# A change to a kernel

A Trainium2 kernel in raw Bass. Each change is traced through the code before it is run; then its result is given, and at the end why.

## The inputs

From the reference program:

~~~python
D_MODEL = 1024
BATCH = 1
SEQ = 1024
DEPTH = 1
CHUNK = 64
CONV_WIDTH = 3
CONV_DIM = D_MODEL // 2
CONV_GROUPS = 8
RET_HEADS = 4
RET_DIM = D_MODEL - CONV_DIM
RET_HEAD_DIM = RET_DIM // RET_HEADS
MIX_DIM = CONV_DIM + RET_DIM
IN_DIM = 3 * CONV_DIM + 4 * RET_DIM
D_FF = 4 * D_MODEL
ROPE_BASE = 10000.0
DECAY_OFFSET = 5.0
EPS = 1e-6
N_MOD = 6
A_HEADS = 8
A_HEAD_DIM = 64
A_WIDTH = A_HEADS * A_HEAD_DIM
IDX_HEADS = 4
IDX_DIM = 64
TOPK_MAX = 256
B_HEADS = 8
B_NOPE_DIM = 64
B_ROPE_DIM = 32
B_QK_DIM = B_NOPE_DIM + B_ROPE_DIM
B_V_DIM = 64
B_WIDTH = B_HEADS * B_V_DIM
Q_LORA = 256
KV_LORA = 128
ROPE_THETA = 10000.0
REL_BUCKETS = 32
REL_MAX_DIST = 128
N_BRANCHES = 2
D_FF_2 = 4 * D_MODEL
Q_BLOCK = 128
NEG_INF = -1e30
IN_SIZES = (A_WIDTH, A_HEAD_DIM, A_HEAD_DIM, IDX_HEADS * IDX_DIM, IDX_DIM, IDX_HEADS,
            Q_LORA, KV_LORA, B_ROPE_DIM, N_BRANCHES * D_MODEL)
D_IN = sum(IN_SIZES)
_drawn_inputs = setup_inputs
def setup_inputs(seed=0):
    out = dict(first_inputs(seed))
    for name, value in second_inputs(seed + 1).items():
        if name != "x":
            out[name + "_2"] = value
    return out
def setup_inputs(seed=0):
    import zlib
    import numpy as np
    out = dict(_drawn_inputs(seed))
    spreads = {}
    factors = {'b_ada': 2.948,
     'g_post_mix': 2.99,
     'g_pre_mlp': 3.041,
     'g_post_mlp': 3.231,
     'attn_norm_g_2': 6.442,
     'b_gate_2': 8.0,
     'q_latent_norm_g_2': 8.0,
     'kv_latent_norm_g_2': 8.0,
     'mlp_norm_g_2': 9.009,
     'final_norm_g_2': 7.423}
    for name, (base, spread) in spreads.items():
        noise = np.random.default_rng([zlib.crc32(name.encode()), seed]).standard_normal(out[name].shape)
        drawn = base * np.exp(spread * noise) if base else spread * noise
        out[name] = __import__('jax').numpy.asarray(drawn.astype(out[name].dtype))
    for name, factor in factors.items():
        out[name] = (out[name] * factor).astype(out[name].dtype)
    return out
~~~

## The kernel

This version passes the check below. Parts that the changes do not touch are left out, as marked.

~~~python
from contextlib import ExitStack
import numpy as np
import concourse.bass as bass
from concourse import mybir
F32 = mybir.dt.float32
F32R = mybir.dt.float32r
BF16 = mybir.dt.bfloat16
I32 = mybir.dt.int32
ALU = mybir.AluOpType
ACT = mybir.ActivationFunctionType
AX = mybir.AxisListType.X
P = 128
S = 1024
D = 1024
KC = D // P
NB = S // P
HALF = 512
DFF = 4 * D
EPS = 1e-6
RET_HEADS, RET_DIM, CHUNK = 4, 128, 64
CONV = 4
A_HEADS, A_DIM = 8, 64
IDX_HEADS, TOPK = 4, 256
B_HEADS, B_NOPE, B_ROPE, B_QK, B_V = 8, 64, 32, 96, 64
BUCKETS = 32
QT = P // A_HEADS
STEPQ = P // BUCKETS
# ... lines 28 to 57 left out
    half = RET_DIM // 2
# ... lines 59 to 99 left out
def build(nc, x, positions, w_ada, w_in, w_out, w_fc1, w_fc2, positions_2, w_in_2, w_uq_2, w_ukv_2,
          w_branch_a_2, w_branch_b_2, w_out_2, w_ff1_2, w_ff2_2, rel_bias_2, vec, const, out):
    ctx = ExitStack()
    with ctx:
        def sem(name):
            return ctx.enter_context(nc.semaphore(name))
# ... lines 106 to 116 left out
        RAW = [place(f"RAW{j}", 1024) for j in range(2)]
        WHI = [place(f"WHI{j}", 1024, F32R) for j in range(2)]
        WLO = [place(f"WLO{j}", 1024, F32R) for j in range(2)]
        H0 = taken[0]
        H = place("H", KC * S, F32R)
        L0 = taken[0]
        L = place("L", KC * S, F32R)
        K0 = taken[0]
# ... lines 125 to 127 left out
        Y = place("Y", KC * S)
        X0 = taken[0]
        X = place("X", KC * S)
        IDN = place("IDN", P)
        SC = place("SC", 16)
# ... lines 133 to 137 left out
        SS = place("SS", 8)
        RS = place("RS", 8)
        SILC = place("SILC", 8)
        ZERO = place("ZERO", 8)
        SSQ = place("SSQ", 8)
        DLT = place("DLT", 8)
        KDEC = place("KDEC", 8)
        assert Y0 % S == 0 and taken[0] <= arena_words - 16, taken[0]
        def region(name, start, words, dt=F32):
            return place(name, words, dt, at=start)
        def chunk(t, k, n=1, rows=slice(0, P)):
            return t[rows, k * S:(k + n) * S]
        XT = region("XT", Y0, 8192)
        ADA = [region(f"ADA{j}", K0 + 1024 * j, S) for j in range(4)]
        ADA_FIRST = [region(f"ADA_FIRST{j}", H0 + S * j if j < 8 else K0 + S * (j - 8), S) for j in range(12)]
# ... lines 153 to 163 left out
        ACC = region("ACC", K0 + 11264, S)
# ... lines 165 to 168 left out
        FH = region("FH", K0, 4 * S, F32R)
        FL = region("FL", K0 + 4096, 4 * S, F32R)
        def half_buffers(name, e, at):
            return [region(f"{name}{j}_{e}", K0 + 1024 * (at + j) + HALF * e, HALF) for j in range(2)]
        YQS, YACCS = [[half_buffers(name, e, 2 * n) for e in range(2)] for n, name in enumerate(["YQ", "YACC"])]
        N32S = [half_buffers("N32A", e, 4) + half_buffers("N32B", e, 6) for e in range(2)]
        BEHIND = [K0 + 11264 + HALF * i for i in range(4)]
        XACC = region("XACC", BEHIND[0], HALF)
        NT = [region(f"NT{j}", BEHIND[1 + j], HALF) for j in range(3)]
        RL = [region(f"RL{j}", K0 + 8192 + 1024 * j, S) for j in range(2)]
# ... lines 179 to 197 left out
        RBS = [region(f"RBS{j}", K0 + 12288 + 256 * j, 256) for j in range(2)]
# ... lines 199 to 208 left out
        WUQ = region("WUQ", K0 + 10240, 2 * S)
        WUKV = region("WUKV", K0 + 12288, S)
# ... lines 211 to 217 left out
        AQH = region("AQH", K0 + 8192, 4 * S, F32R)
# ... lines 219 to 229 left out
        YA = region("YA", K0 + 8192, 4 * S)
# ... lines 231 to 234 left out
        GB = [region(f"GB{j}", K0 + 2048 * j, 2 * S) for j in range(4)]
        MT = region("MT", K0 + 8192, 2 * S)
        A2H = region("A2H", K0, 8 * S, F32R)
        A2L = region("A2L", Y0, 8 * S, F32R)
# ... lines 239 to 245 stand in the diff
        def bank(b, n=1, rows=slice(0, P)):
            return PS[rows, b * HALF:(b + n) * HALF]
        xs = nc.dram_tensor("x_scratch", [P, KC * S], F32).ap()
        gs = nc.dram_tensor("gate_scratch", [16, P, S], F32).ap()
# ... lines 250 to 253 left out
        s_raw = [sem(f"raw_in{j}") for j in range(2)]
# ... lines 255 to 263 left out
        s_w = sem("weight_split")
        s_mm = sem("product_done")
        s_eva = sem("psum_read_by_act")
        s_evv = sem("psum_read_by_dve")
# ... lines 268 to 274 left out
        s_sq = sem("squares")
        s_acc = sem("squares_added")
        s_ss = sem("row_sums_of_squares")
        s_std = sem("root_of_mean_square")
        s_rs = sem("reciprocal_root")
        s_bc = sem("reciprocal_root_spread")
# ... lines 281 to 287 left out
        s_h32 = sem("normed_scaled")
        s_hi = sem("activation_high_part")
        s_lo = sem("activation_low_part")
# ... lines 291 to 318 left out
        s_aqh, s_khh, s_kparts = sem("query_high_parts"), sem("shared_keys_high_part"), sem("shared_keys_low_part")
        s_aq2 = sem("last_queries_moved")
        s_c4, s_aq, s_tpd = sem("tables_in"), sem("queries_moved"), sem("tables_ready")
        s_qk2 = sem("queries_and_mask_copied")
# ... lines 323 to 329 stand in the diff
        block = ctx.enter_context(nc.Block())
        ident = IDN[:, :]
        ones = SC[:, 0:1]
        eps = SC[:, 1:2]
# ... lines 334 to 336 left out
        def vcol(name, k):
            n = VCOL[name] + k
            return VEC[:, n:n + 1]
        def w_tile(w, r0, kc, c0, nc_):
            return w[r0:r0 + kc * P, c0:c0 + nc_].rearrange("(k p) n -> p k n", p=P)
        def k_n(t, kc, n):
            return t[:, 0:kc * n].rearrange("p (k n) -> p k n", k=kc)
# ... lines 344 to 360 left out
        def reads(w):
            who = OWNER[w]
            return (s_eva if who == "act" else s_evv), sum(OWNER[v] == who for v in range(w + 1))
        def w_bank(w):
            return 4 * (w % 2)
        GROUPS = DFF // 512
# ... lines 367 to 372 left out
        HEAD, TAIL = 2, 2
        BLOCKS1 = [(g, e) for e in range(2) for g in range(HEAD)]
        BLOCKS2 = [(g, e) for e in range(2) for g in range(GROUPS - TAIL, GROUPS)]
        def later(m, groups, per_group):
            n = 4 * groups
            return Counts(m.w + per_group * groups, m.act + n, m.dve + n, m.f32 + n, m.hi + n, m.lo + n, m.nlo)
# ... lines 379 to 381 left out
        M1B = after_halves(M1, HEAD)
# ... lines 383 to 388 left out
        def added(n):
            return s_acc, max(n + 1 - KC, 0)
# ... lines 391 to 409 left out
        MLP2 = OUT0 + 8
        for w in range(Z0, BR0):
            OWNER[w] = "act"
        for w in range(BR0, MLP2):
            OWNER[w] = "dve"
        DMAS = {Z0 + Z_OPEN: 2, Z0 + Z_ROPE: 4}
        def loads(w):
            return sum(DMAS.get(v, 1) for v in range(w % 2, w + 1, 2))
# ... lines 418 to 425 stand in the diff
        INDEX_SLOTS = [{2: (0, 1), 4: (2, 3), 6: (4, 5), 7: (6, 7)},
                       {2: (8, 9), 3: (10, 11), 4: (12, 13, 14), 5: (15, 16, 17), 6: (18, 19, 20), 7: (21, 22, 23)}]
        X_STORED = 16 + 16 * KC
        def y_side(q):
# ... lines 430 to 446 left out
        def _(sp):
# ... lines 448 to 499 left out
            sp.dma_start(X[:, :], xs).then_inc(s_xr, 16)
            for h in range(4, 16):
                load_w(W_OUT0 + h, w_tile(w_out, 0, KC, (h % 8) * P, P), KC, P)
            def mlp_loads(m, up, down, halved=False):
                down_v = down.rearrange("(g k p) n -> g p k n", k=4, p=P)
                def group(g, w0):
                    for i in range(8):
                        w = 8 * g + (w0 + i)
                        sp.wait_ge(s_w, w - 1)
                        if i < 4:
                            src = up.rearrange("(k p) n -> p k n", p=P)[:, :, bass.ds(512 * g + i * P, P)]
                            dst = k_n(RAW[i % 2], KC, P)
                        else:
                            src = down_v[bass.ds(g, 1), :, :, 256 * (i - 4):256 * (i - 3)].rearrange("o p k n -> (o p) k n")
# ... lines 514 to 521 stand in the diff
                    with sp.Fori(HEAD, GROUPS - TAIL) as g:
                        group(g, m.w)
                    for n, (g, _) in enumerate(BLOCKS2):
                        group(g, M1T.w + 8 * (n - g))
            mlp_loads(M1B, w_fc1, w_fc2, True)
            for i, (kind, c0, _) in enumerate(Z_TILES):
                w = Z0 + i
                sp.wait_ge(s_w, w - 1)
                dst = k_n(RAW[w % 2], KC, P)
# ... lines 531 to 536 left out
                for to, c, n in pieces:
                    sp.dma_start(dst[:, :, to:to + n], w_tile(w_in_2, 0, KC, c, n)).then_inc(s_raw[w % 2], 16)
                if i == 4:
                    sp.wait_ge(s_lo, M1E.lo)
# ... lines 541 to 561 left out
            def load_branch(m):
                w = BR0 + m
                sp.wait_ge(s_w, w - 1)
                src = w_branch_b_2 if m % 2 else w_branch_a_2
# ... lines 566 to 575 left out
            for dst, name in ((SEL, "sel"), (REACHED, "reach")):
                c, n = CONST_AT[name]
                sp.dma_start(dst[:, :], const[:, c:c + n]).then_inc(s_c4, 16)
# ... lines 579 to 581 left out
            def load_gates(m):
                if m >= 4:
                    sp.wait_ge(s_evv, GATED0 + m - 3)
# ... lines 585 to 591 left out
            for i in range(8):
                w = OUT0 + i
                if i == 2:
                    sp.wait_ge(s_lo, Z_LO + KC)
                    sp.wait_ge(s_xs, X_STORED)
                    sp.dma_start(X[:, :], xs).then_inc(s_xr, 16)
                sp.wait_ge(s_w, w - 1)
# ... lines 599 to 605 stand in the diff
        @block.gpsimd
        def _(pool):
            def split(j, w, loads, n=1024, free=True):
                pool.wait_ge(s_raw[j], 16 * loads)
                if free:
                    pool.wait_ge(s_mm, w - 1)
                nc.gpsimd.tensor_add(WHI[j][:, 0:n], RAW[j][:, 0:n], ZERO[:, 0:1].to_broadcast([P, n])).then_inc(s_whi, 1)
                pool.wait_ge(s_whi, w + 1)
                nc.gpsimd.tensor_sub(WLO[j][:, 0:n], RAW[j][:, 0:n], WHI[j][:, 0:n].bitcast(F32)).then_inc(s_w, 1)
            nc.gpsimd.memset(ZERO[:, :], 0.0).then_inc(s_zero, 1)
# ... lines 616 to 618 left out
            def low_part(w):
                pool.wait_ge(s_whi, w + 1)
                nc.gpsimd.tensor_sub(WLO[w % 2][:, :], RAW[w % 2][:, :], WHI[w % 2][:, :].bitcast(F32)).then_inc(s_w, 1)
# ... lines 622 to 645 left out
            def mlp_splits(m, start, stop):
                with pool.Fori(start, stop) as g:
                    for i in range(8):
                        split(i % 2, 8 * g + (m.w + i), 4 * g + loads(m.w + i))
# ... lines 650 to 673 left out
            for w in range(BR0, MLP2):
                split(w % 2, w, loads(w))
                if w == BR0 + 1:
                    pool.wait_ge(s_tpd, 1)
                    for c in range(4):
                        hi = chunk(AQH, c)
                        nc.gpsimd.tensor_add(hi, chunk(AQP, c), ZERO[:, 0:1].to_broadcast([P, S])).then_inc(s_aqh, 1)
                    pool.wait_ge(s_aqh, 4)
                    for tiles, i0, i1, moved in ((48, 0, 48, s_aq), (64, 48, 64, s_aq2)):
# ... lines 683 to 688 left out
                        pool.wait_ge(s_lg, tiles)
                        if tiles == 48:
# ... lines 691 to 695 left out
                        to = QS[:, :].rearrange("p (i e n) -> p i e n", e=2, n=16)[:, 4 * i0:4 * i1]
                        for e in range(2):
                            nc.gpsimd.tensor_sub(to[64:P, :, e, :], piece(AQP, e), piece(AQH, e).bitcast(F32)).then_inc(moved, 1)
                        for e in range(2):
# ... lines 700 to 706 stand in the diff
            def transpose(dst, src, n=P):
                return nc.tensor.transpose(dst, src, ident[0:n, 0:n])
            def product(w, first_of=None, ready=None):
                pe.wait_ge(s_w, w + 1)
                if w >= 2:
                    pe.wait_ge(*reads(w - 2))
                hi, lo = k_n(WHI[w % 2], KC, P), k_n(WLO[w % 2], KC, P)
                b = w_bank(w)
                for k in range(KC):
                    if first_of is not None:
# ... lines 717 to 723 left out
                last.then_inc(s_mm, 1)
            def sums(r, acc, b):
                for t in range(NB):
                    last = mm(bank(b)[:, t:t + 1], acc[:, t * P:(t + 1) * P], ones, start=True, stop=True)
                last.then_inc(s_ss, 1)
            def spread(r, b):
                pe.wait_ge(s_rs, r + 1)
                for t in range(NB):
                    last = mm(bank(b, 2)[:, t * P:(t + 1) * P], RS[:, t:t + 1].to_broadcast([P, P]), ident,
                              start=True, stop=True)
                last.then_inc(s_bc, 1)
# ... lines 735 to 764 left out
            def ada(g):
                pe.wait_ge(s_msum, KC * g)
                for i in range(8):
                    last = mm(bank(6)[:, 8 * g + i:8 * g + i + 1], MSUM[0 if g < 2 else 1 + g % 2][:, i * P:(i + 1) * P],
                              ones, start=True, stop=True)
# ... lines 770 to 775 left out
            def opening_pair():
# ... lines 777 to 780 left out
                for k, j in order:
                    pe.wait_ge(s_nlo, k + 1)
                    hi, lo = k_n(WHI[j], KC, P), k_n(WLO[j], KC, P)
# ... lines 784 to 848 left out
            def chain_sums(q, stage):
                e = q % 2
                acc = YACCS[y_side(q)][e] if stage == 0 else XACC
# ... lines 852 to 855 left out
            def chain_spread(q, stage):
                e = q % 2
                pe.wait_ge(c_rs, 2 * q + stage + 1)
                for t in range(4):
                    last = mm(bank(2 + stage)[:, t * P:(t + 1) * P], RS[:, 4 * e + t:4 * e + t + 1].to_broadcast([P, P]),
                              ident, start=True, stop=True)
# ... lines 862 to 877 left out
            def half_up(w, e, acts, ready=None, q=None, p=None):
                pe.wait_ge(s_w, w + 1)
                pe.wait_ge(*reads(w - 2))
                hi, lo = k_n(WHI[w % 2], KC, P), k_n(WLO[w % 2], KC, P)
# ... lines 882 to 890 left out
            def half_down(w, e, hidden, lows=None, q=None, p=None):
                pe.wait_ge(s_w, w + 1)
                pe.wait_ge(*reads(w - 2))
                hi, lo = k_n(WHI[w % 2], 4, 256), k_n(WLO[w % 2], 4, 256)
                for k in range(4):
                    if lows is not None:
                        pe.wait_ge(s_lo, lows + k + 1)
                    for c in range(2):
                        if q is not None:
                            chain_products(q, p, 2 * k + c)
                        for n, (wt, a) in enumerate(((hi, hidden[0]), (hi, hidden[1]), (lo, hidden[0]))):
                            last = mm(bank(w_bank(w) + c), wt[:, k, c * P:(c + 1) * P], half(a, k, e),
                                      start=(k == 0 and n == 0), stop=(k == 3 and n == 2))
                last.then_inc(s_mm, 1)
            def chain_ready(q):
                return lambda k: pe.wait_ge(*((c_lop, 4 * q + k + 1) if k < 4 else (c_lod, 4 * q + k - 3)))
            for h in range(16):
                half_up(W_OUT0 + h, h // 8, (H, L), (lambda k: pe.wait_ge(s_lo, k + 1)) if h == 0 else None,
                        0 if h >= 8 else None, h - 8)
            def mlp_products(m, acts, hidden, first_of, between=None):
                (act_hi, act_lo), (hid_hi, hid_lo) = acts, hidden
# ... lines 912 to 919 stand in the diff
                            if not first:
                                pe.wait_ge(s_evv, 4 * g + (m.dve + i - 1))
                        elif i < 6:
                            pe.wait_ge(s_eva, 4 * g + (m.act + i - 1))
                        else:
                            pe.wait_ge(s_evv, 4 * g + (m.dve + i - 5))
                        b = 4 * (i % 2)
                        if i < 4:
                            hi, lo = k_n(WHI[i % 2], KC, P), k_n(WLO[i % 2], KC, P)
                            for k in range(KC):
                                if first and i == 0:
                                    pe.wait_ge(first_of[0], first_of[1] + k + 1)
                                for n, (wt, a) in enumerate(((hi, act_hi), (hi, act_lo), (lo, act_hi))):
                                    for t in range(2):
                                        last = mm(bank(b + t), wt[:, k, :], a[:, k * S + t * HALF:k * S + (t + 1) * HALF],
                                                  start=(k == 0 and n == 0), stop=(k == KC - 1 and n == 2))
                        else:
                            hi, lo = k_n(WHI[i % 2], 4, 256), k_n(WLO[i % 2], 4, 256)
                            for k in range(4):
                                if i == 4:
                                    pe.wait_ge(s_lo, 4 * g + (m.lo + k + 1))
                                for c in range(2):
                                    for n, (wt, a) in enumerate(((hi, hid_hi), (hi, hid_lo), (lo, hid_hi))):
                                        for t in range(2):
                                            last = mm(bank(b + 2 * c + t), wt[:, k, c * P:(c + 1) * P],
                                                      a[:, k * S + t * HALF:k * S + (t + 1) * HALF],
                                                      start=(k == 0 and n == 0), stop=(k == 3 and n == 2))
                        last.then_inc(s_mm, 1)
                        if first and between is not None and i in between:
# ... lines 949 to 956 stand in the diff
            def half_blocks(m, blocks, q):
                for n, (g, e) in enumerate(blocks):
                    for i in range(8):
                        t = 8 * n + i
                        p = t - 16 * (q % 2 == 0)
                        chain = q if 0 <= p < 16 else None
                        if i < 4:
                            ready = chain_ready(q - 1 + e) if i == 0 and n % 2 == 0 and m is M1 else None
                            half_up(m.w + t, e, (H, L), ready, chain, p)
                        else:
                            half_down(m.w + t, e, (FH, FL), m.lo + 4 * n if i == 4 else None, chain, p)
# ... lines 968 to 970 left out
            def index_weights():
                pe.wait_ge(*reads(Z0 + Z_INDEX - 3))
# ... lines 973 to 1014 left out
            def between(i, k):
# ... lines 1016 to 1030 left out
            for u in range(UPS):
# ... lines 1032 to 1039 left out
                if u < 8:
                    at = (512, 768, 640, 896)[u] if u < ROPE_UPS else P * (u - ROPE_UPS)
                    for k in range(2):
                        wt = WUQ[:, k * S + at:k * S + at + P]
# ... lines 1044 to 1046 left out
                elif u < 12:
                    wt = WUKV[:, P * (u - 8):P * (u - 7)]
                    for t in range(2):
                        last = mm(b[:, t * HALF:(t + 1) * HALF], wt, CKVB[:, t * HALF:(t + 1) * HALF], start=True, stop=True)
                elif u < 16:
                    wt = WUKV[:, HALF:]
# ... lines 1053 to 1059 left out
            def logits(n):
                b = ATT[n][0]
                w = att_width(n)
                dst = bank(2 * (n % 2), 2)
# ... lines 1064 to 1144 left out
            def wide(w, a0, first_of):
                pe.wait_ge(s_w, w + 1)
                pe.wait_ge(*reads(w - 2))
                hi, lo = k_n(WHI[w % 2], 4, 256), k_n(WLO[w % 2], 4, 256)
                for k in range(4):
                    if first_of is not None:
                        pe.wait_ge(s_lo, first_of + k + 1)
                    for c in range(2):
                        for n, (wt, a) in enumerate(((hi, H), (hi, L), (lo, H))):
                            for t in range(2):
                                last = mm(bank(w_bank(w) + 2 * c + t), wt[:, k, c * P:(c + 1) * P],
                                          a[:, (a0 + k) * S + t * HALF:(a0 + k) * S + (t + 1) * HALF],
                                          start=(k == 0 and n == 0), stop=(k == 3 and n == 2))
                last.then_inc(s_mm, 1)
            pe.wait_ge(s_pte, 128)
            for m in range(8):
                wide(BR0 + m, 4 * (m % 2), Z_LO + 4 * (m % 2) if m < 2 else None)
            for i in range(8):
                product(OUT0 + i, (s_lo, Z_LO + KC) if i == 0 else None)
            def root_sums():
# ... lines 1165 to 1187 stand in the diff
            def copy_out(w, dst, fn=ACT.Copy, **kw):
                act.wait_ge(s_mm, w + 1)
                return A(dst, bank(w_bank(w), 2), fn, **kw).then_inc(s_eva, 1)
            def root(r, b, n=D):
                act.wait_ge(s_ss, r)
                act.wait_ge(s_rs, r)
                A(SS[:, :], bank(b)[:, 0:NB], ACT.Sqrt, bias=eps, scale=1.0 / n).then_inc(s_std, 1)
            act.wait_ge(s_vt, 1)
            A(VEC[:, 0:NVA + NVB], bank(7)[:, 0:NVA + NVB], ACT.Copy).then_inc(s_vec, 1)
# ... lines 1197 to 1201 left out
            for b in range(NB + 1):
                if b < NB:
# ... lines 1204 to 1207 left out
                    A(SQ[b % 2][:, :], XT[:, b * D:(b + 1) * D], ACT.Square, accum_out=SSQ[:, b:b + 1]).then_inc(s_xsq, 1)
# ... lines 1209 to 1253 left out
            def square(n, src):
                act.wait_ge(*added(n - 2))
                A(sq_buffer(n)[:, :], src, ACT.Square).then_inc(s_sq, 1)
# ... lines 1257 to 1273 left out
            def chain_high(q, k):
# ... lines 1275 to 1278 left out
                else:
                    src = NT[k % 3][:, :] if k < 4 else full
# ... lines 1281 to 1348 left out
                def group(g, first):
                    for i in range(4):
                        act.wait_ge(s_mm, 8 * g + (m.w + i + 1))
                        if not (first and i < 2):
                            act.wait_ge(s_h32, 4 * g + (m.f32 + i - 1))
                        A(RL[i % 2][:, :], bank(4 * (i % 2), 2), ACT.Relu).then_inc(s_eva, 1)
                        act.wait_ge(s_eva, 4 * g + (m.act + i + 1))
                        A(chunk(hid_hi, i), RL[i % 2][:, :], ACT.Square).then_inc(s_hi, 1)
                        if first and between is not None and i in between:
                            between[i]()
# ... lines 1359 to 1458 left out
            for u in range(ROPE_UPS, UPS):
                act.wait_ge(s_up, u + 1)
                b = bank(2 * (u % 4), 2)
                if u < 8:
                    h, scale = 2 * (u - ROPE_UPS), float(B_QK) ** -0.5
# ... lines 1464 to 1540 left out
            for k in range(KC):
                A(chunk(H, k), chunk(YA, k) if k < 4 else chunk(YB, k - 4), ACT.Copy).then_inc(s_hi, 1)
            act.wait_ge(s_mm, OUT0)
            for k in range(KC):
                act.wait_ge(s_evv, reads(BR0 + 2 * (k // 2) + 1)[1])
                A(chunk(H, k), chunk(Y, k), ACT.Copy).then_inc(s_hi, 1)
            for i in range(8):
                act.wait_ge(*reads(OUT0 + i))
                square(KC + i, chunk(X, i))
                A(chunk(A2H, i), chunk(X, i), ACT.Copy, scale=vcol("mlp_norm_g_2", i)).then_inc(s_hi, 1)
# ... lines 1551 to 1568 stand in the diff
            own = [0]
            def link(ins):
                own[0] += 1
                ins.then_inc(s_dve, 1)
                dve.wait_ge(s_dve, own[0])
            def recip(r):
                dve.wait_ge(s_std, r + 1)
                V.reciprocal(RS[:, :], SS[:, :]).then_inc(s_rs, 1)
            def low(src, k, first):
                dve.wait_ge(s_hi, first + k + 1)
                V.tensor_sub(chunk(L, k), src, chunk(H, k).bitcast(F32)).then_inc(s_lo, 1)
# ... lines 1580 to 1590 left out
            def add_square(n):
                dve.wait_ge(s_sq, n + 1 - KC)
                dve.wait_ge(*added(n - 1))
                if n % KC == 0:
                    V.tensor_copy(ACC[:, :], sq_buffer(n)[:, :]).then_inc(s_acc, 1)
                else:
                    V.tensor_add(ACC[:, :], ACC[:, :], sq_buffer(n)[:, :]).then_inc(s_acc, 1)
            def weigh(n):
                g, k = n // KC + 1, n % KC
                if n < ADA_EARLY:
                    dve.wait_ge(s_ada_first[2 * k % 12], 16 * (2 * k // 12 + 1))
                    src = ADA_FIRST[2 * k % 12][:, :]
                else:
                    dve.wait_ge(s_ada_in[n % 4], 16 * ((n - ADA_EARLY) // 4 + 1))
                    src = ADA[n % 4][:, :]
# ... lines 1606 to 1658 left out
            def rotate(w, dst, scale, done):
                src = bank(w_bank(w), 2)
                dve.wait_ge(s_mm, w + 1)
                V.scalar_tensor_tensor(R_T[:, :], src, scale, ROT_C[:, :], ALU.mult, ALU.mult).then_inc(s_rt, 1)
                for lo in (0, 64):
                    hi = 64 - lo
                    ins = V.scalar_tensor_tensor(R_T2[lo:lo + 64, :], src[hi:hi + 64, :], scale,
# ... lines 1666 to 1686 left out
            for w, (kind, h, _) in enumerate(W_IN):
# ... lines 1688 to 1713 left out
                elif kind == "g":
# ... lines 1715 to 1719 left out
                    for t in range(1, NB - 1):
                        ins = V.scalar_tensor_tensor(R_ST[:, t * P:(t + 1) * P], R_ST[:, (t - 1) * P:t * P],
# ... lines 1722 to 1797 left out
            def chain_shifted(q, k):
                src, to = (NT[k % 3][:, :], N32S[x_side(q)][k][:, :]) if k < 4 else (bank(6 + k % 2), bank(6 + k % 2))
                dve.wait_ge(c_nm, KC * q + k + 1)
                V.tensor_scalar(to, src, MODA[:, 16 + k:17 + k], MOD[:, 24 + k:25 + k], ALU.mult, ALU.add).then_inc(c_ts, 1)
            def chain_low(q, k):
                to, hi = half(L, k, q % 2), half(H, k, q % 2).bitcast(F32)
# ... lines 1804 to 1829 left out
            def half_sum(m, n, c, first=False):
                e, w = n // 2, m.w + 8 * n + 4 + c
                dst = chunk(Y, 2 * c, 2).rearrange("p (c s) -> p c s", c=2)[:, :, e * HALF:(e + 1) * HALF]
                src = bank(w_bank(w), 2).rearrange("p (c s) -> p c s", c=2)
# ... lines 1834 to 1901 left out
            def plain_block(m, n, first=False, squares=None):
# ... lines 1903 to 1905 left out
                plain_sums(m, n, first, squares)
            def plain_sums(m, n, first=False, squares=None):
                for c in range(4):
                    half_sum(m, n, c, first)
                    if squares is not None and c:
                        branch_square(squares + 2 * c - 2)
                        branch_square(squares + 2 * c - 1)
                if squares is not None:
                    branch_square(squares + 6)
                    branch_square(squares + 7)
            chain_long(1, M1, 0, True)
# ... lines 1917 to 1923 stand in the diff
                        if not (first and i == 0):
                            dve.wait_ge(s_lo, 4 * g + (m.lo + i))
                        V.tensor_tensor(FT[:, :], RL[i % 2][:, :], RL[i % 2][:, :], ALU.mult).then_inc(s_h32, 1)
                        dve.wait_ge(s_h32, 4 * g + (m.f32 + i + 1))
                        dve.wait_ge(s_hi, 4 * g + (m.hi + i + 1))
# ... lines 1929 to 1958 stand in the diff
            plain_sums(M1T, 3, squares=24)
            chain_recip(3, 0)
            chain_steps(3, 0, 9)
            chain_recip(3, 1)
# ... lines 1963 to 1967 left out
            link(V.tensor_copy(GST[0][:, :], T2S[:, :].bitcast(I32)))
# ... lines 1969 to 1972 left out
            V.tensor_scalar(T2C[:, :], GST[1][:, :], 1.0, None, ALU.add).then_inc(s_sin2, 1)
# ... lines 1974 to 2052 left out
            scale = float(B_QK) ** -0.5
# ... lines 2054 to 2071 left out
            def attended_scaled(g):
                dve.wait_ge(s_rbc, g + 1)
                src, inverse = bank(6 + g % 2)[:, 0:2 * P], RBS[g % 2]
# ... lines 2075 to 2077 left out
                else:
# ... lines 2079 to 2081 left out
                    for r in range(2):
                        rows = slice(64 * r, 64 * r + 64)
                        heads = lambda t: t.rearrange("p (j e c t) -> p j e c t", e=2, c=4, t=STEPQ)
                        for e in range(2):
                            dst = YA[64 * e:64 * e + 64, :].rearrange("p (c b j t) -> p b j c t", c=4, b=NB, t=STEPQ)
# ... lines 2087 to 2130 left out
            for m in range(8):
                w = BR0 + m
                dve.wait_ge(s_mm, w + 1)
                dve.wait_ge(s_g[m % 4], 16 * (m // 4 + 1))
                dst = chunk(Y, 2 * (m // 2), 2)
                psum = bank(w_bank(w), 4)
                if m % 2 == 0:
                    V.tensor_mul(dst, psum, GB[m % 4][:, :]).then_inc(s_evv, 1)
                else:
                    link(V.tensor_mul(MT[:, :], psum, GB[m % 4][:, :]))
                    dve.wait_ge(s_evv, reads(w - 1)[1])
                    V.tensor_add(dst, dst, MT[:, :]).then_inc(s_evv, 1)
            for k in range(KC):
                low(chunk(Y, k), k, M2.hi - 2 * KC)
            dve.wait_ge(s_xr, 32)
            for i in range(9):
                w = OUT0 + i
                if i < 8:
                    dve.wait_ge(s_mm, w + 1)
                    V.tensor_add(chunk(X, i), chunk(X, i), bank(w_bank(w), 2)).then_inc(s_evv, 1)
                if i:
                    dve.wait_ge(s_hi, M2.hi - KC + i)
# ... lines 2153 to 2179 stand in the diff
    import numpy as _np
    import concourse.bacc as _bacc
    from concourse import mybir as _mybir
    from concourse.bass_utils import run_bass_kernel_spmd as _run
    given = {name: _np.ascontiguousarray(a) for name, a in inputs.items()}
    arrays = {"x": given["x"].reshape(S, D), "positions": given["positions"].reshape(1, S)}
# ... lines 2186 to 2198 left out
~~~

## The check

Each version is built for the chip and then run in the instruction-level simulator with its race detector on. The run must end, and the outputs must be finite and agree with the reference within bounds. A version can fail by a data race, a semaphore race, a deadlock, NaN or inf, wrong values, a read of memory that it has not written, or a refusal by the build. The simulator fills memory that was never written with NaN and refuses most reads of bytes that still belong to an earlier tile. The race detector takes semaphore waits and drains, with what follows from them, as order. Queue order serves between TensorE's matmuls and transposes, except in the row-tile case below; on another engine it does not order a compute instruction's write after an earlier compute instruction's read, whatever the distance. It also counts as data races, when nothing orders them, two engines on one PSUM bank and 32-partition quadrant, reads included; two matmuls from different row tiles of one tiling mode into one bank and quadrant; and two Pool instructions in which different Q7 cores both read or both write the same 16 partitions, the cores being counted from each operand's start partition. A wait on an engine's compute instruction covers its earlier compute instructions. Most reads of SBUF or PSUM bytes last written under another tensor's name are refused, padding included.

## Change 1, to the kernel above

~~~diff
--- before.py
+++ after.py
@@ -239,7 +239,7 @@
         F2H = region("F2H", L0, 4 * S, F32R)
         F2L = region("F2L", L0 + 4096, 4 * S, F32R)
         F2SUM = region("F2SUM", H0, 8 * S)
-        RS2 = region("RS2", K0 + 12288, S)
+        MS2 = region("MS2", K0 + 12288, S)
         XG = region("XG", Y0, 8 * S)
         OT = [region(f"OT{j}", K0 + 1024 * j, S) for j in range(4)]
         PS = ctx.enter_context(nc.psum_tensor("PS", [P, 8 * HALF], F32))
@@ -323,7 +323,7 @@
         s_tab, s_tp = sem("bias_table_in"), sem("bias_steps_product")
         s_step, s_pbz = sem("steps"), sem("probability_tails_zeroed")
         s_g = [sem(f"gates_in{j}") for j in range(4)]
-        s_rs2, s_f2, s_x2 = sem("squared_reciprocal_root"), sem("down_sum_scaled"), sem("last_residual_added")
+        s_ms2 = sem("mean_square_spread")
         s_fin, s_ft = sem("final_scaled"), sem("final_transposed")
         s_fo = [sem("final_copied_by_act"), sem("final_copied_by_dve")]
         s_out = [sem(f"out_stored{j}") for j in range(4)]
@@ -418,8 +418,12 @@
         M2 = Counts(MLP2, sum(v == "act" for v in OWNER.values()), sum(v == "dve" for v in OWNER.values()),
                     M1E.f32, M1E.hi + 3 * KC, M1E.lo + 3 * KC, 0)
         assert M2.w % 2 == 0
+        LAST = later(M2, GROUPS - 1, 8)
+        ED = KDEC
         def half(t, k, e):
             return t[:, k * S + e * HALF:k * S + (e + 1) * HALF]
+        def half_pair(t, c, e):
+            return chunk(t, 2 * c, 2).rearrange("p (c s) -> p c s", c=2)[:, :, e * HALF:(e + 1) * HALF]
         Z_LO = M1E.lo
         UPS = 17
         ROPE_UPS = 4
@@ -514,8 +518,16 @@
                             dst = k_n(RAW[i % 2], 4, 256)
                         sp.dma_start(dst, src).then_inc(s_raw[i % 2], 16)
                 if not halved:
-                    with sp.Fori(0, GROUPS) as g:
+                    with sp.Fori(0, GROUPS - 1) as g:
                         group(g, m.w)
+                    for i in range(12):
+                        w = LAST.w + i
+                        sp.wait_ge(s_w, w - 1)
+                        if i < 4:
+                            src, dst = w_tile(up, 0, KC, DFF - HALF + i * P, P), k_n(RAW[i % 2], KC, P)
+                        else:
+                            src, dst = w_tile(down, DFF - HALF, 4, 256 * (i % 4), 256), k_n(RAW[i % 2], 4, 256)
+                        sp.dma_start(dst, src).then_inc(s_raw[i % 2], 16)
                 else:
                     for n, (g, _) in enumerate(BLOCKS1):
                         group(g, M1.w + 8 * (n - g))
@@ -599,7 +611,9 @@
                 sp.dma_start(k_n(RAW[w % 2], KC, P), w_tile(w_out_2, 0, KC, i * P, P)).then_inc(s_raw[w % 2], 16)
             mlp_loads(M2, w_ff1_2, w_ff2_2)
             for t in range(NB):
-                sp.wait_ge(s_fo[t % 2], t // 2 + 1)
+                sp.wait_ge(s_fo[0], t + 1)
+                if t >= 4:
+                    sp.wait_ge(s_fo[1], t - 3)
                 sp.dma_start(out[t * P:(t + 1) * P, :], OT[t % 4][:, :]).then_inc(s_out[t % 4], 16)
             for j in range(4):
                 sp.wait_ge(s_out[j], 16 * NB // 4)
@@ -700,7 +714,9 @@
                             zero = ZERO[64 * e:64 * e + 64, 0:1].rearrange("p (o n) -> p o n", o=1)
                             zero = zero.broadcast_to([64, 4 * (i1 - i0), 16])
                             nc.gpsimd.tensor_add(to[0:64, :, e, :], piece(AQH, e).bitcast(F32), zero).then_inc(moved, 1)
-            mlp_splits(M2, 0, GROUPS)
+            mlp_splits(M2, 0, GROUPS - 1)
+            for i in range(12):
+                split(i % 2, LAST.w + i, loads(LAST.w + i))
         @block.tensor
         def _(pe):
             mm = nc.tensor.matmul
@@ -912,8 +928,8 @@
                 if first_of is not None:
                     pe.wait_ge(s_eva, m.act)
                     pe.wait_ge(s_evv, m.dve)
-                def group(g, first):
-                    for i in range(8):
+                def group(g, first, tiles=8):
+                    for i in range(tiles):
                         w = 8 * g + (m.w + i)
                         pe.wait_ge(s_w, w + 1)
                         if i < 2:
@@ -949,8 +965,9 @@
                             between[i]()
                 if first_of is not None:
                     group(0, True)
-                    with pe.Fori(1, GROUPS) as g:
+                    with pe.Fori(1, GROUPS - 1) as g:
                         group(g, False)
+                    group(GROUPS - 1, False, 4)
                 else:
                     with pe.Fori(HEAD, GROUPS - TAIL) as g:
                         group(g, False)
@@ -1165,23 +1182,70 @@
                 pe.wait_ge(*added(2 * KC - 1))
                 sums(7, ACC, 6)
             def root_spread():
-                spread(7, 2)
-                pe.wait_ge(s_rs2, 1)
+                pe.wait_ge(s_std, 8)
+                for t in range(NB):
+                    last = mm(bank(2, 2)[:, t * P:(t + 1) * P], SS[:, t:t + 1].to_broadcast([P, P]), ident,
+                              start=True, stop=True)
+                last.then_inc(s_bc, 1)
+                pe.wait_ge(s_ms2, 1)
             mlp_products(M2, (A2H, A2L), (F2H, F2L), (s_lo, M2.lo - KC), {1: root_sums, 3: root_spread})
-            def final_t(t):
-                if t >= 4:
-                    pe.wait_ge(s_fo[t % 2], t // 2 - 1)
-                for k in range(KC):
-                    last = transpose(bank(2 * ((t + 3) % 4), 2)[:, k * P:(k + 1) * P], XG[:, k * S + t * P:k * S + (t + 1) * P])
-                last.then_inc(s_ft, 1)
-            pe.wait_ge(s_evv, reads(MLP2 - 1)[1] + 4 * GROUPS)
-            pe.wait_ge(s_fin, KC)
-            for t in range(NB):
-                if t == 3:
-                    pe.wait_ge(*added(3 * KC - 1))
-                    sums(8, ACC, 4)
+            def last_down(j):
+                w, e, b = LAST.w + 4 + j, j // 4, 4 * (j % 2)
+                pe.wait_ge(s_w, w + 1)
+                if j < 2:
+                    pe.wait_ge(s_eva, LAST.act + 3 + j)
+                else:
+                    pe.wait_ge(s_evv, LAST.dve + j - 1)
+                hi, lo = k_n(WHI[w % 2], 4, 256), k_n(WLO[w % 2], 4, 256)
+                for k in range(4):
+                    if j == 0:
+                        pe.wait_ge(s_lo, LAST.lo + k + 1)
+                    for c in range(2):
+                        for n, (wt, a) in enumerate(((hi, F2H), (hi, F2L), (lo, F2H))):
+                            last = mm(bank(b + c), wt[:, k, c * P:(c + 1) * P], half(a, k, e),
+                                      start=(k == 0 and n == 0), stop=(k == 3 and n == 2))
+                last.then_inc(s_mm, 1)
+            def final_sums(e, b):
+                pe.wait_ge(s_rs, 8)
+                pe.wait_ge(s_acc, KC + 2 * e + 2)
+                pe.wait_ge(s_sq, KC + 4 * e + 4)
+                for t in range(4):
+                    mm(bank(b)[:, t:t + 1], ident, ED[:, 4 * e + t:4 * e + t + 1], start=True, stop=False)
+                    for n, src in enumerate((ACC, RL[1])):
+                        for c in range(2):
+                            last = mm(bank(b)[:, t:t + 1], src[:, c * HALF + t * P:c * HALF + (t + 1) * P], ones,
+                                      start=False, stop=(n == 1 and c == 1))
+                last.then_inc(s_ss, 1)
+            def final_t(t, b, first, stop):
+                pe.wait_ge(s_fin, KC * (t // 4) + stop)
+                for k in range(first, stop):
+                    last = transpose(bank(b, 2)[:, k * P:(k + 1) * P], XG[:, k * S + t * P:k * S + (t + 1) * P])
+                if stop == KC:
+                    last.then_inc(s_ft, 1)
+            for j in range(8):
+                last_down(j)
+                if j == 4:
+                    final_sums(0, 2)
+                    final_t(0, 6, 0, KC)
                     pe.wait_ge(s_std, 9)
-                final_t(t)
+                    final_t(1, 2, 0, KC)
+                if j == 5:
+                    pe.wait_ge(s_fo[0], 1)
+                    final_t(2, 6, 0, KC)
+                    pe.wait_ge(s_fo[0], 2)
+                    final_t(3, 2, 0, KC)
+            pe.wait_ge(s_fo[0], 3)
+            final_t(4, 6, 0, 6)
+            pe.wait_ge(s_fo[0], 4)
+            final_t(5, 2, 0, 6)
+            pe.wait_ge(s_evv, LAST.dve + 7)
+            final_t(6, 0, 0, 6)
+            for t, b in ((4, 6), (5, 2), (6, 0)):
+                final_t(t, b, 6, KC)
+            pe.wait_ge(s_evv, LAST.dve + 8)
+            final_sums(1, 4)
+            pe.wait_ge(s_std, 10)
+            final_t(7, 4, 0, KC)
         @block.scalar
         def _(act):
             A = nc.scalar.activation
@@ -1551,18 +1615,44 @@
             act.wait_ge(*added(2 * KC - 1))
             def squared_roots():
                 act.wait_ge(s_bc, 7)
-                A(RS2[:, :], bank(2, 2), ACT.Square).then_inc(s_rs2, 1)
+                A(MS2[:, :], bank(2, 2), ACT.Square).then_inc(s_ms2, 1)
             mlp_act(M2, F2H, {1: lambda: root(7, 6), 3: squared_roots})
-            for k in range(KC):
-                act.wait_ge(s_x2, k // 2 + 1)
-                square(2 * KC + k, chunk(X, k))
-            root(8, 4)
-            for t in range(0, NB, 2):
+            def final_square(e, c):
+                n = 4 * e + c
+                act.wait_ge(s_evv, LAST.dve + n + 1)
+                if n == 0:
+                    act.wait_ge(s_h32, LAST.f32 + 4)
+                if c >= 2:
+                    act.wait_ge(s_acc, KC + 2 * e + 1)
+                if n == 4:
+                    act.wait_ge(s_acc, KC + 2)
+                if n == 5:
+                    act.wait_ge(s_ss, 8)
+                A(RL[c % 2][:, :].rearrange("p (c s) -> p c s", c=2), half_pair(F2SUM, c, e), ACT.Square).then_inc(s_sq, 1)
+            def final_root(e, b):
+                act.wait_ge(s_ss, 8 + e)
+                act.wait_ge(s_rs, 8 + e)
+                A(SS[:, 4 * e:4 * e + 4], bank(b)[:, 0:4], ACT.Sqrt, bias=ZERO[:, 0:1], scale=1.0 / D).then_inc(s_std, 1)
+            def final_out(t, b, columns):
                 act.wait_ge(s_ft, t + 1)
-                act.wait_ge(s_rs, 9)
+                act.wait_ge(s_rs, 9 + t // 4)
                 if t >= 4:
-                    act.wait_ge(s_out[t % 4], 16 * (t // 4))
-                A(OT[t % 4][:, :], bank(2 * ((t + 3) % 4), 2), ACT.Copy, scale=RS[:, t:t + 1]).then_inc(s_fo[0], 1)
+                    act.wait_ge(s_out[t % 4], 16)
+                A(OT[t % 4][:, 0:columns], bank(b, 2)[:, 0:columns], ACT.Copy, scale=RS[:, t:t + 1]).then_inc(s_fo[0], 1)
+            for c in range(4):
+                final_square(0, c)
+            final_square(1, 0)
+            final_root(0, 2)
+            final_out(0, 6, S)
+            final_out(1, 2, S)
+            final_out(2, 6, S)
+            final_square(1, 1)
+            final_out(3, 2, S)
+            final_square(1, 2)
+            final_square(1, 3)
+            final_root(1, 4)
+            for t, b in ((4, 6), (5, 2), (6, 0), (7, 4)):
+                final_out(t, b, HALF)
         @block.vector
         def _(dve):
             V = nc.vector
@@ -1917,7 +2007,7 @@
             plain_sums(M1, 1)
             plain_block(M1, 2, True)
             plain_block(M1, 3)
-            def mlp_dve(m, acc, hid_hi, hid_lo, squares, between=None, at_last=None, start=0):
+            def mlp_dve(m, acc, hid_hi, hid_lo, between=None, start=0):
                 def group(g, first, last):
                     for i in range(4):
                         dve.wait_ge(s_eva, 4 * g + (m.act + i + 1))
@@ -1929,30 +2019,26 @@
                         V.tensor_sub(chunk(hid_lo, i), FT[:, :], chunk(hid_hi, i).bitcast(F32)).then_inc(s_lo, 1)
                         if first and between is not None and i in between:
                             between[i]()
-                    for c in range(4):
-                        dve.wait_ge(s_mm, 8 * g + (m.w + 4 + c + 1))
+                    for c in range(0 if last else 4):
                         dst = chunk(acc, 2 * c, 2)
                         if first:
-                            V.tensor_copy(dst, bank(4 * (c % 2), 4)).then_inc(s_evv, 1)
+                            two = lambda t: t.rearrange("p (o s) -> p o s", s=S)
+                            dve.wait_ge(s_ms2, 1)
+                            link(V.tensor_tensor(two(dst), two(chunk(X, 2 * c, 2)),
+                                                 two(MS2[:, :]).broadcast_to([P, 2, S]), ALU.mult))
                         else:
                             dve.wait_ge(s_evv, 4 * g + (m.dve + c))
-                            V.tensor_tensor(dst, dst, bank(4 * (c % 2), 4), ALU.add).then_inc(s_evv, 1)
-                        if last:
-                            if at_last is not None:
-                                at_last(c)
-                            for k in (2 * c - 1, 2 * c):
-                                if k >= 0:
-                                    add_square(squares + k)
+                        dve.wait_ge(s_mm, 8 * g + (m.w + 4 + c + 1))
+                        V.tensor_tensor(dst, dst, bank(4 * (c % 2), 4), ALU.add).then_inc(s_evv, 1)
                 if start == 0:
                     group(0, True, False)
                     with dve.Fori(1, GROUPS - 1) as g:
                         group(g, False, False)
                     group(GROUPS - 1, False, True)
-                    add_square(squares + KC - 1)
                 else:
                     with dve.Fori(HEAD, GROUPS - TAIL) as g:
                         group(g, False, False)
-            mlp_dve(M1B, Y, FH, FL, None, start=HEAD)
+            mlp_dve(M1B, Y, FH, FL, start=HEAD)
             plain_block(M1T, 0)
             plain_block(M1T, 1, squares=16)
             chain_long(2, M1T, 2, False)
@@ -2153,27 +2239,45 @@
                     V.scalar_tensor_tensor(chunk(A2L, i - 1), chunk(X, i - 1), vcol("mlp_norm_g_2", i - 1),
                                            chunk(A2H, i - 1).bitcast(F32), ALU.mult, ALU.subtract).then_inc(s_lo, 1)
                     add_square(KC + i - 1)
-            def last_sum(c):
-                dst = chunk(F2SUM, 2 * c, 2)
-                dve.wait_ge(s_evv, M2.dve + 4 * (GROUPS - 1) + c + 1)
-                if c == 0:
-                    dve.wait_ge(s_mm, M2.w + 8 * GROUPS - 4)
-                    dve.wait_ge(s_rs2, 1)
+            def mean_squares():
+                dve.wait_ge(s_std, 8)
+                link(V.tensor_tensor(SSQ[:, :], SS[:, :], SS[:, :], ALU.mult))
+                V.scalar_tensor_tensor(ED[:, :], SSQ[:, :], D * EPS, SSQ[:, :], ALU.mult, ALU.mult).then_inc(s_rs, 1)
+            def final_sum(e, c):
+                n = 4 * e + c
+                dve.wait_ge(s_evv, LAST.dve + n)
+                dve.wait_ge(s_mm, LAST.w + 4 + n + 1)
+                dst = half_pair(F2SUM, c, e)
+                V.tensor_tensor(dst, dst, bank(4 * (n % 2), 2).rearrange("p (c s) -> p c s", c=2), ALU.add).then_inc(s_evv, 1)
+                dve.wait_ge(s_evv, LAST.dve + n + 1)
                 for k in (2 * c, 2 * c + 1):
-                    V.tensor_tensor(chunk(F2SUM, k), chunk(F2SUM, k), RS2[:, :], ALU.mult).then_inc(s_f2, 1)
-                dve.wait_ge(s_f2, 2 * c + 2)
-                V.tensor_add(chunk(X, 2 * c, 2), chunk(X, 2 * c, 2), dst).then_inc(s_x2, 1)
-                dve.wait_ge(s_x2, c + 1)
-                for k in (2 * c, 2 * c + 1):
-                    V.tensor_scalar(chunk(XG, k), chunk(X, k), vcol("final_norm_g_2", k), None, ALU.mult).then_inc(s_fin, 1)
-            mlp_dve(M2, F2SUM, F2H, F2L, 2 * KC, {1: lambda: recip(7)}, last_sum)
-            recip(8)
-            dve.wait_ge(s_rs, 9)
-            for t in range(1, NB, 2):
+                    V.tensor_scalar(half(XG, k, e), half(F2SUM, k, e), vcol("final_norm_g_2", k), None, ALU.mult
+                                    ).then_inc(s_fin, 1)
+                if c == 1:
+                    dve.wait_ge(s_sq, KC + n + 1)
+                    if e:
+                        dve.wait_ge(s_ss, 8)
+                    V.tensor_add(ACC[:, :], RL[0][:, :], RL[1][:, :]).then_inc(s_acc, 1)
+                if c == 2:
+                    dve.wait_ge(s_sq, KC + n + 1)
+                    dve.wait_ge(s_acc, KC + 2 * e + 1)
+                    V.tensor_add(ACC[:, :], ACC[:, :], RL[0][:, :]).then_inc(s_acc, 1)
+            def final_recip(e):
+                dve.wait_ge(s_std, 9 + e)
+                V.reciprocal(RS[:, 4 * e:4 * e + 4], SS[:, 4 * e:4 * e + 4]).then_inc(s_rs, 1)
+            mlp_dve(M2, F2SUM, F2H, F2L, {1: mean_squares})
+            for c in range(4):
+                final_sum(0, c)
+            final_sum(1, 0)
+            final_recip(0)
+            for c in range(1, 4):
+                final_sum(1, c)
+            final_recip(1)
+            dve.wait_ge(s_rs, 10)
+            for t, b in ((4, 6), (5, 2), (6, 0), (7, 4)):
                 dve.wait_ge(s_ft, t + 1)
-                if t >= 4:
-                    dve.wait_ge(s_out[t % 4], 16 * (t // 4))
-                V.tensor_scalar(OT[t % 4][:, :], bank(2 * ((t + 3) % 4), 2), RS[:, t:t + 1], None, ALU.mult).then_inc(s_fo[1], 1)
+                dve.wait_ge(s_out[t % 4], 16)
+                V.tensor_scalar(OT[t % 4][:, HALF:S], bank(b, 2)[:, HALF:S], RS[:, t:t + 1], None, ALU.mult).then_inc(s_fo[1], 1)
 _MATRICES = ["w_ada", "w_in", "w_out", "w_fc1", "w_fc2", "w_in_2", "w_uq_2", "w_ukv_2", "w_branch_a_2", "w_branch_b_2",
              "w_out_2", "w_ff1_2", "w_ff2_2"]
 def kernel(**inputs):
~~~

### Trace

1. The diff, hunk by hunk.
- RS2 becomes MS2 (K0+12288, S words). s_rs2, s_f2 and s_x2 go; s_ms2 comes.
- LAST = later(M2, 7, 8), ED = KDEC (8 words) and half_pair are added.
- SP runs 7 groups, then 12 tiles from LAST.w (RAW, s_raw), and the output loop gets new s_fo waits.
- Pool gets 7 groups plus 12 splits.
- PE: the last group keeps 4 up tiles; root_spread spreads SS into banks 2-3; last_down uses banks 0-1 and 4-5; final_sums uses banks 2 and 4; final_t uses banks 6, 2, 0, 4.
- ACT: squares of half pairs into RL, a root per half, outputs.
- DVE: group 0 seeds F2SUM with X*MS2; mean_squares, final_sum, final_recip and half outputs are added.

2. Is the algebra the same? Before, x2 = X + F2SUM/m, with m = mean square + eps. Now y = X*m + F2SUM = m*x2. SS is sqrt(m), so MS2 = Square(spread SS) = m. `D * EPS` times SSQ times SSQ gives D*eps*m². The identity product puts ED in column t, the squares add to it, and scale 1/D with bias zero gives sqrt(mean(y²) + eps*m²). XG = y*g divided by that equals the reference's final norm. The values agree.

3. Do the weight tiles agree? LAST.w = M2.w + 56, even, so i%2 equals w%2. For i = 4..11, `256 * (i % 4)` runs 0, 256, 512, 768 twice; last_down(j) uses w = LAST.w+4+j, with e = j//4 and column pair j%4. final_sum(e, c) waits `LAST.w + 4 + n + 1`, which is exactly that tile. loads(LAST.w+i) is loads(M2.w+i)+28, what `4 * g + loads(...)` would give at g = 7. Each w raises s_mm once, so `s_mm, w - 1` still frees the buffers.

4. Group 0 on DVE: F2SUM lies on H0, and the seed is now written before its own s_mm wait. Can PE still be reading H in the OUT0 products? By then DVE has passed `s_eva, m.act + i + 1` for i = 0..3. ACT raised those after s_mm M2.w+4, and PE matmuls complete in order, so all H reads are over. DVE's own H reads in low() raised s_lo, which PE consumed before that s_mm. X is ordered for DVE by its earlier s_hi waits, since ACT waited reads(OUT0+i). MS2 is guarded by `s_ms2, 1`, and link orders seed before add. The view [P,1,S] broadcast to [P,2,S] matches dst.

5. Can group 0 deadlock? PE root_sums after i = 1 gives s_ss 7; ACT root(7,6) gives s_std 8; DVE mean_squares needs only that. PE root_spread after i = 3 needs s_std 8, then waits s_ms2. ACT reaches squared_roots after its i = 3, needing s_h32 +2, which DVE raised before mean_squares. DVE then waits s_ms2 while PE has been released. No cycle. PE passing s_std 8 also covers ACT's read of bank 6 before down tiles use 4-7; s_ms2 covers banks 2-3.

6. Counters entering the tail. root(r) waits s_ss r, so sums(7) leaves s_ss at 7; s_std is 8 and the ED instruction brings s_rs to 8. Squares and sums KC..2KC-1 leave s_sq and s_acc at 8. The tail gives s_ss 8, 9; s_std 9, 10; s_rs 9, 10; s_acc 9, 10, 11, 12; s_sq 9 to 16. final_sums(1) asks s_acc 12 and s_sq 16; final_root(1) asks s_ss 9. All match.

7. PSUM in last_down. j = 0 and 1 wait s_eva LAST.act+3 and +4, the Relu reads of banks 0-1 and 4-5. j = 4 waits s_evv LAST.dve+3, the n = 2 read of banks 0-1; j = 7 waits +6, the n = 5 read of 4-5. The upper banks 2-3 and 6-7 were last read in group 6, and the last group's i = 0, 1 waits (M2.dve+27, +28) cover both.

8. Banks in the closing part.
- final_sums(0, 2) uses bank 2; final_t(0) banks 6-7; final_t(1, 2) follows s_std 9, after ACT read bank 2.
- t = 2 on 6 waits s_fo[0] 1, t = 3 on 2 waits 2, t = 4 on 6 waits 3, t = 5 on 2 waits 4; ACT's outputs come in that order.
- t = 6 on 0-1 waits LAST.dve+7, the n = 6 read.
- final_sums(1, 4) waits +8, and t = 7 waits s_std 10.
- For t >= 4 ACT reads bank b and DVE bank b+1, so those reads never meet.

One column's accumulation group closes before the next start. The Trainium skill's PSUM page says first_mm clears bits, not data, so finished columns stay.

9. RL and ACC reuse, where ACT writes after reads by others.
- n = 0 waits LAST.f32+4, DVE's last RL multiply. ACT's own Square reads are ordered through s_hi, s_lo, PE, s_mm and s_evv.
- n = 2, 3 wait s_acc 9, the add of RL0+RL1.
- n = 4 waits s_acc 10, the read of RL0.
- n = 5 waits s_ss 8, PE's read of RL1.
- n = 6, 7 wait s_acc 11.

ACC's rewrite at e = 1 waits s_ss 8; the first rewrite follows mean_squares' s_std 8, which implies sums(7) ended.

10. Small tiles. SS columns are overwritten after s_rs 8 (DVE read) and s_ss 8 (PE read, earlier in order). ED has the name KDEC, so no alias arises; its old uses lie in lines left out, far earlier. PE reads ED after s_rs 8. final_recip writes the same half that outputs read later under s_rs 9 or 10.

11. XG over A2L: the first write follows s_mm LAST.w+5, after every up product. final_t(0..3) reads columns below 512, written by e = 0 (s_fin 8). `KC * (t // 4) + stop` asks 14 for k < 6 and 16 for all. OT over A2H is written after s_ft, also later.

12. Can the tail deadlock? DVE final_recip(0) waits s_std 9; ACT gets there after final_square(1, 0), which needs s_evv +5 from final_sum(1, 0), issued before the recip and needing only j = 4. PE final_sums(0) needs squares 0-3 and s_acc 10, both available. Then outputs 0-2 need s_ft 1-3; j = 5 needs +4. final_square(1, 1) needs final_sum(1, 1), so j = 5, done. s_fin 14 is raised before DVE waits on s_sq. SP stores t = 0..3 on s_fo[0] alone, freeing OT by s_out 16. Nothing closes a cycle.

13. Weighing: no fault is met. The riskiest new access is the early seed of F2SUM over H; the `s_eva, 4 * g + (m.act + i + 1)` waits close it. The next is RL[1] read by PE, closed by `s_ss, 8`. What stays unseen is KDEC's old use and the ACT loop bounds. The forecast is a pass.

Verdict before the run: it passes the check (chance of passing: 87 in 100).

### Result

The version passed the check. It also gave the right result on a Trainium2 chip.

## Why change 1 passed

A near version failed with a data race:

~~~text
RaceCondition: Single-core race (core 0)
READ(RS_68) without proper synchronization with prior op WRITE(RS_68) which is DVE instruction #1637, but this READ is only synchronized with DVE instructions through #1636.
Prior Instruction I-19368 : DVE Reciprocal wait:S[root_of_mean_square]>=10 out=[dt.float32@RS_68_set+4:[[8, 128], [1, 4]]] in=[dt.float32@SS_67_set+4:[[8, 128], [1, 4]]]  update:S[reciprocal_root]++1
[cut]
~~~

From that version to this one:

~~~diff
--- before.py
+++ after.py
@@ -2274,4 +2274,5 @@
                 final_sum(1, c)
             final_recip(1)
+            dve.wait_ge(s_rs, 10)
             for t, b in ((4, 6), (5, 2), (6, 0), (7, 4)):
                 dve.wait_ge(s_ft, t + 1)
~~~

The tail's easiest break is on the Vector queue. `final_recip(1)` writes `RS[:, 4:8]`, and the next loop passes `RS[:, t:t + 1]` for t = 4 to 7 as a per-partition scalar. Queue order alone does not make that read safe: the Trainium skill's VectorE page says the DRAIN does not protect a same-engine read after write, and reports such scalars read stale on trn2.

The line that closes it is `dve.wait_ge(s_rs, 10)`. The mean-square instruction brings `s_rs` to 8 and the two reciprocals bring it to 9 and 10, so 10 means the second one has finished.

The loop's other waits do not help. `s_ft` 5 to 8 follow transposes, and even the last depends on nothing later than `s_std` 10, which the reciprocal itself waits for. `s_out` 16 follows the stores of t = 0 to 3, which use the first half of `RS`.

The near version lacks only that wait. Its message names the writer: a Reciprocal waiting `root_of_mean_square` >= 10, with output at `RS_68_set+4`, four columns. The reader is not printed; it is likely the t = 4 output instruction. ACT's own reads are covered by `act.wait_ge(s_rs, 9 + t // 4)`. The near version on a chip: not run.

The trace in hindsight. Step 10 touches the deciding place: outputs read `RS` "later under s_rs 9 or 10". It neither quotes the Vector wait nor says that same-queue order would be too weak, and step 13 ranks other accesses as riskiest.

Step 12 is false in "s_fin 14 is raised before DVE waits on s_sq". `s_fin` reaches 14 at `final_sum(1, 2)`, after Vector waits on `s_sq` for 10, 11 and 14; only the wait for 15 comes later. Those three squares do not need s_fin 14, so no cycle follows.

KDEC's earlier use and the ACT loop bounds rested on left-out lines. The pass settles them for the simulator, and the chip run gave the right result.

To carry over. When a change makes an engine compute a per-partition scalar and use it in its next instructions, check for a wait on that producer's own final count; neither queue order nor waits on other engines that do not follow the producer will serve.
